# A change to a kernel

A Trainium2 kernel in Tile. Each change is traced through the code before it is run; then its result is given, and at the end why.

## The inputs

From the reference program:

~~~python
D_MODEL = 1024
BATCH = 1
SEQ = 256
DEPTH = 2
HEAD_DIM = 64
N_MIXERS = 2
DSW_GROUPS = ((128, 1), (512, 4), (2048, 16))
DSW_N_GROUPS = len(DSW_GROUPS)
DSW_HEADS_PER_GROUP = D_MODEL // (2 * HEAD_DIM)
DSW_HEADS = DSW_N_GROUPS * DSW_HEADS_PER_GROUP
DSW_OUT_WIDTH = DSW_HEADS_PER_GROUP * HEAD_DIM
MOBA_HEADS = D_MODEL // HEAD_DIM
MOBA_BLOCK = 256
MOBA_TOPK = 3
MOBA_Q_CHUNK = 32
D_FF = 4 * D_MODEL
REL_BUCKETS = 32
REL_MAX_DISTANCE = 2048
BIAS_HEADS = max(DSW_HEADS, MOBA_HEADS)
N_A_LAYERS = (DEPTH + 1) // 2
N_B_LAYERS = DEPTH // 2
EPS = 1e-6
NEG = -1e30
SCALE = HEAD_DIM ** -0.5
kernel_name = "hybrid_dilated_moba_sqrelu"
_drawn_inputs = setup_inputs
def setup_inputs(seed: int = 0) -> dict:
    key = jax.random.key(seed)
    ks = jax.random.split(key, 16)
    D = D_MODEL
    nrm = lambda k, shape, s: jax.random.normal(k, shape, jnp.float32) * s
    a_qkv_cols = 3 * DSW_HEADS * HEAD_DIM
    b_qkv_cols = 3 * MOBA_HEADS * HEAD_DIM
    return {
        "x": nrm(ks[0], (BATCH, SEQ, D), 1.0),
        "rel_bias": nrm(ks[1], (REL_BUCKETS, BIAS_HEADS), 0.3),
        "norm_mix": 1.0 + nrm(ks[2], (DEPTH, D), 0.02),
        "norm_ffn": 1.0 + nrm(ks[3], (DEPTH, D), 0.02),
        "a_w_qkv": nrm(ks[4], (N_A_LAYERS, D, a_qkv_cols), D ** -0.5),
        "a_q_gain": 1.0 + nrm(ks[5], (N_A_LAYERS, HEAD_DIM), 0.02),
        "a_k_gain": 1.0 + nrm(ks[6], (N_A_LAYERS, HEAD_DIM), 0.02),
        "a_w_o": nrm(ks[7], (N_A_LAYERS, DSW_OUT_WIDTH, D), DSW_OUT_WIDTH ** -0.5),
        "b_w_qkv": nrm(ks[8], (N_B_LAYERS, D, b_qkv_cols), D ** -0.5),
        "b_q_gain": 1.0 + nrm(ks[9], (N_B_LAYERS, HEAD_DIM), 0.02),
        "b_k_gain": 1.0 + nrm(ks[10], (N_B_LAYERS, HEAD_DIM), 0.02),
        "b_w_o": nrm(ks[11], (N_B_LAYERS, MOBA_HEADS * HEAD_DIM, D), (MOBA_HEADS * HEAD_DIM) ** -0.5),
        "ffn_w1": nrm(ks[12], (DEPTH, D, D_FF), D ** -0.5),
        "ffn_w2": nrm(ks[13], (DEPTH, D_FF, D), 0.5 * D_FF ** -0.5),
    }
def setup_inputs(seed=0):
    import zlib
    import numpy as np
    out = dict(_drawn_inputs(seed))
    spreads = {}
    factors = {'norm_mix': 5.769,
     'norm_ffn': 3.67,
     'a_q_gain': 8.0,
     'a_k_gain': 8.0,
     'b_q_gain': 8.0,
     'b_k_gain': 8.0}
    for name, (base, spread) in spreads.items():
        noise = np.random.default_rng([zlib.crc32(name.encode()), seed]).standard_normal(out[name].shape)
        drawn = base * np.exp(spread * noise) if base else spread * noise
        out[name] = __import__('jax').numpy.asarray(drawn.astype(out[name].dtype))
    for name, factor in factors.items():
        out[name] = (out[name] * factor).astype(out[name].dtype)
    return out
~~~

## The kernel

This version passes the check below. Lines that stand in the diff are not repeated here, as marked.

~~~python
import math
from contextlib import ExitStack
import numpy as np
import concourse.bass as bass
import concourse.tile as tile
from concourse import mybir
from concourse.masks import make_identity
from concourse._compat import with_exitstack
F32 = mybir.dt.float32
F32R = mybir.dt.float32r
AF = mybir.ActivationFunctionType
ALU = mybir.AluOpType
AX = mybir.AxisListType
P = 128
S = 256
NT = 2
D = 1024
HD = 64
DFF = 4096
REL_BUCKETS = 32
REL_MAX_DISTANCE = 2048
GROUPS = ((128, 1), (512, 4), (2048, 16))
NG = 3
HG = 8
HB = 16
EPS = 1e-6
NEG = -1e30
# ... lines 28 to 33 stand in the diff
    half = REL_BUCKETS // 2
    large = half + (np.log(np.maximum(n, 1) / half) / math.log(REL_MAX_DISTANCE / half) * half).astype(np.int64)
    bucket = np.where(n < half, n, np.minimum(large, REL_BUCKETS - 1))
    onehot = (np.arange(REL_BUCKETS)[:, None] == bucket[None, :]).astype(np.float32)
    mask_a = np.zeros((NG * HG, NV), np.float32)
    for g, (window, dil) in enumerate(GROUPS):
        ok = (dist >= 0) & (dist <= window) & (dist % dil == 0)
        mask_a[g * HG:(g + 1) * HG] = np.where(ok, 0.0, NEG)[None, :]
    mask_b = np.broadcast_to(np.where(dist >= 0, 0.0, NEG)[None, :], (HB, NV)).astype(np.float32)
    return onehot, mask_a, mask_b
@with_exitstack
def trunk(ctx, tc, x, rel_bias, norm_mix, norm_ffn, a_w_qkv, a_q_gain, a_k_gain, a_w_o,
          b_w_qkv, b_q_gain, b_k_gain, b_w_o, ffn_w1, ffn_w2, onehot, mask_a, mask_b, out):
    nc = tc.nc
    const = ctx.enter_context(tc.tile_pool(name="const", bufs=1))
    wp = ctx.enter_context(tc.tile_pool(name="wp", bufs=1))
    act = ctx.enter_context(tc.tile_pool(name="act", bufs=1))
    small = ctx.enter_context(tc.tile_pool(name="small", bufs=6))
    dram = ctx.enter_context(tc.tile_pool(name="dram", bufs=1, space=bass.MemoryType.DRAM))
    ps = ctx.enter_context(tc.tile_pool(name="ps", bufs=1, space=bass.MemoryType.PSUM))
# ... lines 54 to 89 stand in the diff
    st = {"dma": 0, "slice": 0, "first": 0, "beat": 0, "seq": 0}
# ... lines 91 to 100 stand in the diff
            return False
# ... lines 102 to 110 stand in the diff
        return True
    def weight(key, k):
        i = index[key, k // 2]
        while st["slice"] < 2 * i + k % 2 + 1:
            assert next_slice(), (key, k)
        return split[i][0][:, k % 2, :], split[i][1][:, k % 2, :]
    def used(key, k):
        done.add(index[key, k // 2])
        while st["first"] in done:
            st["first"] += 1
    def defer(beats, fn):
        st["seq"] += 1
        later.append((st["beat"] + beats, st["seq"], fn))
    def beat(n=1):
        for _ in range(n):
            st["beat"] += 1
            while True:
                due = sorted(e for e in later if e[0] <= st["beat"])
                if not due:
                    break
                later.remove(due[0])
                due[0][2]()
            if st["beat"] % 2 == 0:
                next_slice()
    def flush():
        while later:
            e = min(later)
            later.remove(e)
            e[2]()
    def mm3(acc, a, b, first, last):
        nc.tensor.matmul(acc, lhsT=a[0], rhs=b[0], start=first, stop=False)
# ... lines 142 to 158 stand in the diff
    rev = const.tile([P, P], F32, name="rev")
    nc.gpsimd.memset(rev, 0.0)
    nc.gpsimd.affine_select(out=rev, in_=rev, compare_op=ALU.not_equal, fill=1.0, base=-(P - 1),
                            pattern=[[1, P]], channel_multiplier=1)
    spread = const.tile([P, S + 1], F32, name="spread")
    nc.gpsimd.memset(spread, 0.0)
    nc.gpsimd.affine_select(out=spread, in_=spread, compare_op=ALU.not_equal, fill=1.0, base=1,
# ... lines 166 to 202 stand in the diff
        if layer == "a":
            for blk, (g, y, off) in enumerate(((0, 0, 0), (0, 1, 0), (1, 1, 0), (2, 1, 0), (0, 0, 1))):
                src = bass.AP(tensor=vdram_a.tensor, offset=vdram_a.offset + ((g * HG + 2 * p) * 2 + y) * 256 + off,
                              ap=[[1, P], [512, 2], [1, P]])
                nc.scalar.dma_start(b[:, :, blk * P:(blk + 1) * P], src)
        else:
            for c0, n, y in ((0, S, 0), (S, P, P)):
                src = bass.AP(tensor=vdram_b.tensor, offset=vdram_b.offset + 2 * p * NV + y,
                              ap=[[1, P], [NV, 2], [1, n]])
                nc.scalar.dma_start(b[:, :, c0:c0 + n], src)
        return b
    u = {}
    rstd = {}
    def norm_transpose(which, half, t, natural):
        if t == 0:
            u[half] = tuple(act.tile([P, 4, S], F32R, tag=f"u{half}{s}", bufs=1, name=f"u{s}_{which}_{half}")
                            for s in ("h", "l"))
        tp = bank("tp", f"ut_{which}_{half}_{t}")
# ... lines 221 to 241 stand in the diff
            for t in range(NT):
                for b in range(2):
                    c0 = P * t + 1 - b
                    nc.tensor.matmul(sp[:, t:t + 1], lhsT=spread[:, c0:c0 + P], rhs=ss[:, b:b + 1],
                                     start=b == 0, stop=b == 1)
            ss = sp[:, 0:NT]
        ms = small.tile([P, NT], F32, tag="ms", name=f"ms_{which}")
        nc.vector.tensor_scalar(ms, ss, 1.0 / D, EPS, op0=ALU.mult, op1=ALU.add)
        r = small.tile([P, NT], F32, tag="rstd", name=f"rstd_{which}")
        if which % 2:
            nc.vector.reciprocal(r, ms)
        else:
            nc.gpsimd.tensor_tensor(r, ms, mhalf[:, 0:NT], op=ALU.pow)
        for t in range(NT):
            rstd[t] = r[:, t:t + 1]
    def norm_half(which, half, natural=False, lead=2):
        for t in range(NT):
            defer(lead + t, lambda t=t: norm_transpose(which, half, t, natural))
        if half == 1:
            defer(lead + 4, lambda: norm_scale(which, natural))
# ... lines 262 to 281 stand in the diff
                    if t == 1 and k % 2:
                        used(key, k)
# ... lines 284 to 328 stand in the diff
            [(p, a, None) for p in range(npair) for a in range(2)]
        nst = len(steps) // npair
        bias, probs, turned, o, den, ob = {}, {}, {}, {}, {}, {}
        def blocks(a, t):
            if layer == "b":
                return [(1, None, 0), (1, None, 1), (0, None, 0)]
            own = [(t, g, t) for g in range(NG)]
# ... lines 336 to 354 stand in the diff
                den[p] = small.tile([P, NT, 2], F32, tag="den", name=f"den_{layer}_{p}")
                o[p] = bank("o", f"o_{layer}_{p}")
            nmax = small.tile([P, NT], F32, tag="nmax", name=f"nmax_{layer}_{n}")
            for qt in range(NT):
                mine = [i for i in range(len(bl)) if bl[i][0] == qt]
                if not mine:
                    continue
                lv = L[:, mine[0] * P:(mine[-1] + 1) * P]
                nc.vector.tensor_reduce(nmax[:, qt:qt + 1], lv, op=ALU.max, axis=AX.X, negate=True)
                nc.scalar.activation(lv, lv, AF.Exp, bias=nmax[:, qt:qt + 1], accum_out=den[p][:, qt, a:a + 1])
            probs[n] = L
            if n % nst == nst - 1 and p + 2 < npair:
                bias[p + 2] = load_bias(layer, p + 2)
        def turn(n):
            p, a, t = steps[n]
            w = len(blocks(a, t)) * P
# ... lines 371 to 377 stand in the diff
                nc.scalar.activation(pT[:, :w], tp[:, :w], AF.Copy)
        def weigh(n):
            p, a, t = steps[n]
            bl = blocks(a, t)
            for i, (qt, g, kt) in enumerate(bl):
                v = V[g if layer == "a" else p // 4]
                col = ((p % 4) * 2 + a) * HD
                nc.tensor.matmul(o[p][:, (qt * 2 + a) * HD:(qt * 2 + a + 1) * HD], lhsT=turned[n][:, i * P:(i + 1) * P],
                                 rhs=v[:, kt, col:col + HD], start=i == 0 or bl[i - 1][0] != qt,
                                 stop=i == len(bl) - 1 or bl[i + 1][0] != qt)
            if n % nst == nst - 1:
                rd = small.tile([P, 4], F32, tag="rd", name=f"rd_{layer}_{p}")
                nc.vector.reciprocal(rd, den[p].rearrange("p t i -> p (t i)"))
                z = ob[p] = act.tile([P, S], F32, tag="ob", bufs=2, name=f"ob_{layer}_{p}")
                nc.vector.tensor_tensor(z.rearrange("p (a d) -> p a d", d=HD),
                                        o[p][:, 0:S].rearrange("p (a d) -> p a d", d=HD),
                                        rd.unsqueeze(2).to_broadcast([P, 4, HD]), op=ALU.mult)
        def finish(p):
            if p % 4 == 0:
                oT[p // 4] = tuple(act.tile([P, 4, S], F32R, tag="ol", bufs=4, name=f"o{s}_{layer}_{p}") for s in "hl")
            tp = bank("tp", f"ot_{layer}_{p}")
            for t in range(NT):
                nc.tensor.transpose(out=tp[:, t * P:(t + 1) * P], in_=ob[p][:, t * P:(t + 1) * P], identity=rev)
            hi, lo = (z[:, p % 4, :] for z in oT[p // 4])
            i = tp[:, 0:S]
            if layer == "b":
                hi, lo = (z.rearrange("p (b t q) -> p t q b", b=2, t=2) for z in (hi, lo))
# ... lines 405 to 431 stand in the diff
                mm3(acc[t], (hi[:, k, q], lo[:, k, q]), weight(key, k),
                    hc == 0 and k == 0, hc == nhc - 1 and k == 3)
                if t == 1 and k % 2:
                    used(key, k)
                beat()
    def add_half(n, acc, scale=None):
        for t in range(NT):
            hs = h[:, t, n * 512:(n + 1) * 512]
            if scale is None:
                nc.vector.tensor_add(hs, acc[t], hs)
            else:
                nc.vector.scalar_tensor_tensor(hs, acc[t], scale[t], hs, op0=ALU.mult, op1=ALU.add)
    def ffn(i, after):
        hid, y = {}, {}
        def up(j):
            key = ("up", i, j)
            hh, hl = hid[j] = tuple(act.tile([P, 4, S], F32R, tag="ol", bufs=4, name=f"h{s}_{i}_{j}") for s in "hl")
            first = j == 0
# ... lines 450 to 456 stand in the diff
                defer(2, lambda: nc.scalar.activation(ho, r, AF.Copy))
                defer(3, lambda: nc.vector.tensor_sub(lo, r, ho.bitcast(F32)))
            for c, ks in [(c, r) for r in (range(4), range(4, 8)) for c in range(4)] if first else \
                    [(c, range(8)) for c in range(4)]:
                b, off = (c, 0) if first else (c // 2, c % 2 * S)
                if b not in banks:
                    banks[b] = bank("acc" if b < 2 else "o", f"up_{i}_{j}_{b}")
                o = banks[b][:, off:off + S]
                for k in ks:
                    whi, wlo = weight(key, k)
                    uh, ul = ux(k, slice(0, S))
                    cols = slice(c * P, (c + 1) * P)
                    nc.tensor.matmul(o, lhsT=whi[:, cols], rhs=uh, start=k == 0, stop=False)
                    nc.tensor.matmul(o, lhsT=whi[:, cols], rhs=ul, start=False, stop=False)
                    nc.tensor.matmul(o, lhsT=wlo[:, cols], rhs=uh, start=False, stop=k == 7)
                    if c == 3 and k % 2:
                        used(key, k)
                    if k % 2:
                        beat()
                if ks[-1] == 7 and first:
                    relu2(b, c, 1)
                elif ks[-1] == 7 and c % 2:
                    relu2(b, c - 1, 2)
        def down(j):
            hh, hl = hid[j]
            for n in range(2):
                key = ("down", i, j, n)
                if j == 0:
                    y[n] = [bank("so"[n], f"y_{i}_{n}_{t}") for t in range(NT)]
                for k in range(4):
                    for t in range(NT):
                        q = slice(t * P, (t + 1) * P)
                        mm3(y[n][t], (hh[:, k, q], hl[:, k, q]), weight(key, k), j == 0 and k == 0, j == 7 and k == 3)
                        if t == 1 and k % 2:
                            used(key, k)
                        beat()
                if j == 7:
                    after(n, y[n])
        up(0)
        for j in range(8):
            if j < 7:
                up(j + 1)
            down(j)
# ... lines 500 to 527 stand in the diff
    wo_group("b", 1, acc[1], 1, range(4), 2)
    add_half(1, acc[1])
    norm_half(3, 1)
    ov = out[0].rearrange("(p t) d -> p t d", t=NT)
    def to_out(n, y):
        for t in range(NT):
            hs = h[:, t, n * 512:(n + 1) * 512]
            nc.vector.scalar_tensor_tensor(hs, y[t], rstd[t], hs, op0=ALU.mult, op1=ALU.add)
            nc.sync.dma_start(ov[:, t, n * 512:(n + 1) * 512], hs)
    ffn(1, to_out)
    flush()
_INS = ["x", "rel_bias", "norm_mix", "norm_ffn", "a_w_qkv", "a_q_gain", "a_k_gain", "a_w_o",
        "b_w_qkv", "b_q_gain", "b_k_gain", "b_w_o", "ffn_w1", "ffn_w2"]
def kernel(**inputs):
    import concourse.bacc as _bacc
    from concourse.bass_utils import run_bass_kernel_spmd as _run
    nc = _bacc.Bacc("TRN2", target_bir_lowering=False, num_devices=1)
    arrays, args = {}, []
    def give(name, a):
        a = np.ascontiguousarray(a)
        arrays[f"in_{name}_dram"] = a
        args.append(nc.dram_tensor(f"in_{name}_dram", a.shape, mybir.dt.from_np(a.dtype), kind="ExternalInput").ap())
    for name in _INS:
        give(name, inputs[name])
    for name, a in zip(("onehot", "mask_a", "mask_b"), _constants()):
        give(name, a)
    args.append(nc.dram_tensor("out_0_dram", (1, S, D), F32, kind="ExternalOutput").ap())
    with tile.TileContext(nc) as tc:
        trunk(tc, *args)
    r = _run(nc, [arrays], core_ids=[0])
    return r.results[0]["out_0_dram"]
~~~

## The check

Each version is built for the chip and then run in the instruction-level simulator with its race detector on. The run must end, and the outputs must be finite and agree with the reference within bounds. A version can fail by a data race, a semaphore race, a deadlock, NaN or inf, wrong values, a read of memory that it has not written, or a refusal by the build. The simulator fills memory that was never written with NaN and refuses most reads of bytes that still belong to an earlier tile. Tile gives a tile its slot at its first write; tiles of one tag take their slots in the order in which the code first writes them, while other ready work may be reordered; a deadlock over slots is found when the kernel is built.

## Change 1, to the kernel above

~~~diff
--- before.py
+++ after.py
@@ -28,6 +28,7 @@
 NV = 512
 RAW = 5
 SPLIT = 7
+NPT = 10
 def _constants():
     dist = 255 - np.arange(NV)
     n = np.maximum(dist, 0)
@@ -54,36 +55,41 @@
     ctx.enter_context(tc.manual_schedule())
     def bank(tag, name):
         return ps.tile([P, 512], F32, tag=tag, bufs=2, name=name)
-    def work(name):
-        return act.tile([P, 512], F32, tag="work", bufs=10, name=name)
+    def work(tag, bufs, name):
+        return act.tile([P, 512], F32, tag=tag, bufs=bufs, name=name)
     units, index = [], {}
-    def plan(key, src, rows, cols):
+    def plan(key, src, rows, gain=None):
         for k in range(rows // 256):
             index[key, k] = len(units)
-            units.append(src[k * 256:(k + 1) * 256, cols])
-    order_a = [(w, c) for c in range(NG) for w in "qk"] + [("v", c) for c in range(NG)]
-    order_b = [(w, c) for c in range(2) for w in "qkv"]
-    def plan_qkv(layer, w, order, n):
-        for what, c in order:
-            col = "qkv".index(what) * n * 512 + c * 512
-            plan((layer, what, c), w, D, slice(col, col + 512))
+            units.append((src[k * 256:(k + 1) * 256], None if gain is None else gain + 2 * k))
+    order_a = [[(w, g, hf) for w, g in two] for hf in range(2)
+               for two in ((("q", 0), ("q", 1)), (("q", 2), ("k", 0)), (("k", 1), ("k", 2)))]
+    order_a += [[("v", 0, 0), ("v", 1, 0)], [("v", 2, 0), ("v", 2, 1)], [("v", 0, 1), ("v", 1, 1)]]
+    order_b = [[(w, c, 0), (w, c, 1)] for w, c in (("q", 0), ("k", 0), ("q", 1), ("k", 1), ("v", 0), ("v", 1))]
+    def plan_qkv(layer, w, order, n, gain):
+        for i, ((what, g, hf), (what2, g2, hf2)) in enumerate(order):
+            c0 = ("qkv".index(what) * n + g) * 512 + hf * 256
+            step = ("qkv".index(what2) * n + g2) * 512 + hf2 * 256 - c0
+            src = w[:, c0:c0 + 512] if step == 256 else \
+                w[:, c0 - hf * 256:c0 - hf * 256 + 2 * step].rearrange("k (a n) -> k a n", n=step)[:, :, hf * 256:hf * 256 + 256]
+            plan((layer, i), src, D, gain)
     def plan_ffn(i):
         def up(j):
-            plan(("up", i, j), ffn_w1[i], D, slice(j * 512, (j + 1) * 512))
+            plan(("up", i, j), ffn_w1[i][:, j * 512:(j + 1) * 512], D, 16 + 8 * i)
         up(0)
         for j in range(8):
             if j < 7:
                 up(j + 1)
             for n in range(2):
-                plan(("down", i, j, n), ffn_w2[i][j * 512:(j + 1) * 512], 512, slice(n * 512, (n + 1) * 512))
-    plan_qkv("a", a_w_qkv[0], order_a, NG)
+                plan(("down", i, j, n), ffn_w2[i][j * 512:(j + 1) * 512, n * 512:(n + 1) * 512], 512)
+    plan_qkv("a", a_w_qkv[0], order_a, NG, 0)
     for n in range(2):
-        plan(("wo", "a", n), a_w_o[0], 512, slice(n * 512, (n + 1) * 512))
+        plan(("wo", "a", n, 0), a_w_o[0][:, n * 512:(n + 1) * 512], 512)
     plan_ffn(0)
-    plan_qkv("b", b_w_qkv[0], order_b, 2)
+    plan_qkv("b", b_w_qkv[0], order_b, 2, 8)
     for hc in range(2):
         for n in range(2):
-            plan(("wo", "b", n, hc), b_w_o[0][hc * 512:(hc + 1) * 512], 512, slice(n * 512, (n + 1) * 512))
+            plan(("wo", "b", n, hc), b_w_o[0][hc * 512:(hc + 1) * 512, n * 512:(n + 1) * 512], 512)
     plan_ffn(1)
     raw, split = {}, {}
     done = set()
@@ -91,10 +97,20 @@
     later = []
     def next_dma():
         i = st["dma"]
-        if i < len(units):
-            raw[i] = wp.tile([P, 2, 512], F32, tag="raw", bufs=RAW, name=f"raw_{i}")
-            nc.sync.dma_start(raw[i], units[i].rearrange("(c p) n -> p c n", p=P))
-            st["dma"] += 1
+        if i >= len(units):
+            return
+        raw[i] = wp.tile([P, 2, 512], F32, tag="raw", bufs=RAW, name=f"raw_{i}")
+        src = units[i][0]
+        if len(src.shape) == 2:
+            src, dst = src.rearrange("(c p) n -> p c n", p=P), raw[i]
+        else:
+            src, dst = src.rearrange("(c p) a n -> p c a n", p=P), raw[i].rearrange("p c (a n) -> p c a n", a=2)
+        if i < 4 or len(src.shape) == 4:
+            for c in range(2):
+                nc.sync.dma_start(dst[:, c], src[:, c])
+        else:
+            nc.sync.dma_start(dst, src)
+        st["dma"] += 1
     def next_slice():
         i, c = divmod(st["slice"], 2)
         if i >= len(units) or i >= st["first"] + SPLIT:
@@ -102,9 +118,15 @@
         if c == 0:
             split[i] = (wp.tile([P, 2, 512], F32R, tag="hi", bufs=SPLIT, name=f"hi_{i}"),
                         wp.tile([P, 2, 512], F32R, tag="lo", bufs=SPLIT, name=f"lo_{i}"))
-        hi, lo = split[i]
-        nc.scalar.activation(hi[:, c, :], raw[i][:, c, :], AF.Copy)
-        nc.vector.tensor_sub(lo[:, c, :], raw[i][:, c, :], hi[:, c, :].bitcast(F32))
+        w, hi, lo = raw[i][:, c, :], split[i][0][:, c, :], split[i][1][:, c, :]
+        gain = units[i][1]
+        if gain is None:
+            nc.scalar.activation(hi, w, AF.Copy)
+            nc.vector.tensor_sub(lo, w, hi.bitcast(F32))
+        else:
+            g = gt[:, gain + c:gain + c + 1]
+            nc.scalar.activation(hi, w, AF.Copy, scale=g)
+            nc.vector.scalar_tensor_tensor(lo, w, g, hi.bitcast(F32), op0=ALU.mult, op1=ALU.subtract)
         st["slice"] += 1
         if c == 1:
             next_dma()
@@ -142,17 +164,15 @@
         nc.tensor.matmul(acc, lhsT=a[0], rhs=b[1], start=False, stop=False)
         nc.tensor.matmul(acc, lhsT=a[1], rhs=b[0], start=False, stop=last)
     h = const.tile([P, NT, D], F32, name="h")
+    xv = x[0].rearrange("(p t) d -> p t d", t=NT)
     gst = const.tile([36, P], F32, name="gst")
     nc.scalar.dma_start(gst[0:16, :], norm_mix.rearrange("l (c p) -> (l c) p", p=P))
-    nc.scalar.dma_start(gst[16:32, :], norm_ffn.rearrange("l (c p) -> (l c) p", p=P))
-    for i, g in enumerate((a_q_gain, a_k_gain, b_q_gain, b_k_gain)):
-        for j in range(2):
-            nc.scalar.dma_start(gst[32 + i:33 + i, j * HD:(j + 1) * HD], g)
-    xv = x[0].rearrange("(p t) d -> p t d", t=NT)
-    nc.sync.dma_start(h[:, 0, :], xv[:, 0, :])
-    next_dma()
-    nc.sync.dma_start(h[:, 1, :], xv[:, 1, :])
-    for _ in range(RAW - 1):
+    nc.sync.dma_start(h[:, 0, 0:512], xv[:, 0, 0:512])
+    nc.sync.dma_start(h[:, 1, 0:512], xv[:, 1, 0:512])
+    for _ in range(2):
+        next_dma()
+    nc.sync.dma_start(h[:, :, 512:], xv[:, :, 512:])
+    for _ in range(RAW - 2):
         next_dma()
     ident = const.tile([P, P], F32, name="ident")
     make_identity(nc, ident)
@@ -166,37 +186,52 @@
                             pattern=[[-1, S + 1]], channel_multiplier=2)
     mhalf = const.tile([P, 16], F32, name="mhalf")
     nc.gpsimd.memset(mhalf, -0.5)
-    gps = bank("tp", "gps")
-    nc.tensor.transpose(out=gps[:, 0:36], in_=gst, identity=ident[0:36, 0:36])
+    warm = const.tile([P, 1], F32, name="warm")
+    nc.scalar.activation(warm, ident[:, 0:1], AF.Exp)
     gt = const.tile([P, 36], F32, name="gt")
-    nc.vector.tensor_copy(gt, gps[:, 0:36])
     gqk = {}
-    for i, layer in enumerate("ab"):
-        gqk[layer] = const.tile([P, 1], F32, name=f"gqk_{layer}")
-        nc.vector.scalar_tensor_tensor(gqk[layer], gt[:, 32 + 2 * i:33 + 2 * i], HD ** -0.5,
-                                       gt[:, 33 + 2 * i:34 + 2 * i], op0=ALU.mult, op1=ALU.mult)
+    def gains(r0, r1, name):
+        gps = bank("tp", f"gps_{name}")
+        nc.tensor.transpose(out=gps[:, r0:r1], in_=gst[r0:r1, :], identity=ident[r0:r1, r0:r1])
+        nc.vector.tensor_copy(gt[:, r0:r1], gps[:, r0:r1])
+    gains(0, 16, "mix")
+    def other_gains():
+        rest = const.tile([20, P], F32, name="rest")
+        nc.scalar.dma_start(rest[0:16, :], norm_ffn.rearrange("l (c p) -> (l c) p", p=P))
+        for i, g in enumerate((a_q_gain, a_k_gain, b_q_gain, b_k_gain)):
+            src = bass.AP(tensor=g.tensor, offset=g.offset, ap=[[HD, 1], [0, 2], [1, HD]])
+            nc.scalar.dma_start(rest[16 + i:17 + i, :].rearrange("o (j d) -> o j d", j=2), src)
+        def turned():
+            gps = bank("tp", "gps_rest")
+            nc.tensor.transpose(out=gps[:, 0:20], in_=rest, identity=ident[0:20, 0:20])
+            nc.vector.tensor_copy(gt[:, 16:36], gps[:, 0:20])
+            for i, layer in enumerate("ab"):
+                gqk[layer] = const.tile([P, 1], F32, name=f"gqk_{layer}")
+                nc.vector.scalar_tensor_tensor(gqk[layer], gt[:, 32 + 2 * i:33 + 2 * i], HD ** -0.5,
+                                               gt[:, 33 + 2 * i:34 + 2 * i], op0=ALU.mult, op1=ALU.mult)
+        defer(6, turned)
     vdram_a = dram.tile([NG * HG, 2, NV // 2], F32, name="vdram_a")
     vdram_b = dram.tile([HB, NV], F32, name="vdram_b")
     def bias_vectors():
         rel = const.tile([REL_BUCKETS, NG * HG], F32, name="rel")
-        oh = const.tile([REL_BUCKETS, NV], F32, name="oh")
+        oh = work("pT", NPT, "oh")[:REL_BUCKETS]
         nc.scalar.dma_start(rel, rel_bias)
         nc.scalar.dma_start(oh, onehot)
         for layer, n, mask, dst in (("a", NG * HG, mask_a, vdram_a), ("b", HB, mask_b, vdram_b)):
-            mv = work(f"mv_{layer}")
+            mv = work("pT", NPT, f"mv_{layer}")
             nc.scalar.dma_start(mv[:n], mask)
             def vectors(layer=layer, n=n, dst=dst, mv=mv):
                 vps = bank("tp", f"vps_{layer}")
                 nc.tensor.matmul(vps[:n], lhsT=rel[:, :n], rhs=oh, start=True, stop=True)
-                vec = work(f"vec_{layer}")
+                vec = work("pT", NPT, f"vec_{layer}")
                 if layer == "a":
                     nc.vector.tensor_add(vec[:n].rearrange("r (b a) -> r a b", b=2),
                                          vps[:n].rearrange("r (a b) -> r a b", b=2),
                                          mv[:n].rearrange("r (a b) -> r a b", b=2))
-                    nc.sync.dma_start(dst.rearrange("r b a -> r (b a)"), vec[:n])
+                    nc.scalar.dma_start(dst.rearrange("r b a -> r (b a)"), vec[:n])
                 else:
                     nc.vector.tensor_add(vec[:n], vps[:n], mv[:n])
-                    nc.sync.dma_start(dst, vec[:n])
+                    nc.scalar.dma_start(dst, vec[:n])
             defer(8 if layer == "a" else 12, vectors)
     def load_bias(layer, p):
         b = act.tile([P, 2, 640], F32, tag="bias", bufs=2, name=f"bias_{layer}_{p}")
@@ -221,21 +256,18 @@
         for c in range(4):
             k = 4 * half + c
             nc.tensor.transpose(out=tp[:, c * P:(c + 1) * P], in_=h[:, t, k * P:(k + 1) * P], identity=ident)
-        row = (0, 2, 1, 3)[which] * 8 + 4 * half
         hi, lo = u[half]
-        for c in range(4):
-            g = gt[:, row + c:row + c + 1]
-            if natural:
-                a, b = (z[:, c, :].rearrange("p (q t) -> p t q", t=NT)[:, t, :] for z in (hi, lo))
-            else:
-                a, b = (z[:, c, t * P:(t + 1) * P] for z in (hi, lo))
-            i = tp[:, c * P:(c + 1) * P]
-            nc.scalar.activation(a, i, AF.Copy, scale=g)
-            nc.vector.scalar_tensor_tensor(b, i, g, a.bitcast(F32), op0=ALU.mult, op1=ALU.subtract)
+        i = tp.rearrange("p (c q) -> p c q", c=4)
+        if natural:
+            hi, lo = (z.rearrange("p c (q t) -> p t c q", t=NT)[:, t] for z in (hi, lo))
+        else:
+            hi, lo = (z[:, :, t * P:(t + 1) * P] for z in (hi, lo))
+        nc.scalar.activation(hi, i, AF.Copy)
+        nc.vector.tensor_sub(lo, i, hi.bitcast(F32))
     def norm_scale(which, natural):
         ss = small.tile([P, NT], F32, tag="ss", name=f"ss_{which}")
         for t in range(NT):
-            sq = act.tile([P, D], F32, tag="sq", bufs=1, name=f"sq_{which}_{t}")
+            sq = act.tile([P, D], F32, tag="junk", bufs=1, name=f"sq_{which}_{t}")
             nc.scalar.activation(sq, h[:, t, :], AF.Square, accum_out=ss[:, t:t + 1])
         if natural:
             sp = bank("tp", f"ssn_{which}")
@@ -262,20 +294,25 @@
     def ux(k, cols):
         hi, lo = u[k // 4]
         return hi[:, k % 4, cols], lo[:, k % 4, cols]
-    V, qkT, oT = {}, {}, {}
-    def project(layer, order, extra=None):
-        for n, (what, c) in enumerate(order):
-            key = (layer, what, c)
-            nm = f"{layer}{what}{c}"
-            acc = [bank("acc", f"acc_{nm}_{t}") for t in range(NT)] if n == 0 else [None, None]
+    V, T, oT = {}, {}, {}
+    def project(layer, order):
+        ng = NG if layer == "a" else 2
+        for what in "qk":
+            T[what] = act.tile([P, ng, 4, S], F32, tag=f"{what}T", bufs=1, name=f"{what}T_{layer}")
+        for g in range(ng):
+            V[g] = act.tile([P, NT, 512], F32, tag="v", bufs=3, name=f"v_{layer}{g}")
+        for n, pieces in enumerate(order):
+            key = (layer, n)
+            nm = f"{layer}{n}"
+            acc = {}
             passes = [(0, range(4)), (1, range(4)), (0, range(4, 8)), (1, range(4, 8))] if n == 0 else \
                 [(0, range(8)), (1, range(8))]
-            rs = None
-            if what != "v":
+            norms = pieces[0][0] != "v"
+            if norms:
                 rs = act.tile([P, NT, 8], F32, tag="rs", bufs=3, name=f"rs_{nm}")
             zs = {}
             for t, ks in passes:
-                if acc[t] is None:
+                if t not in acc:
                     acc[t] = bank("acc", f"acc_{nm}_{t}")
                 for k in ks:
                     mm3(acc[t], ux(k, slice(t * P, (t + 1) * P)), weight(key, k), k == 0, k == 7)
@@ -284,45 +321,45 @@
                     beat()
                 if ks[-1] != 7:
                     continue
-                if what == "v":
-                    if t == 0:
-                        V[c] = act.tile([P, NT, 512], F32, tag="v", bufs=3, name=f"v_{nm}")
-                    nc.scalar.activation(V[c][:, t, :], acc[t], AF.Copy, scale=rstd[t])
+                if not norms:
+                    for i, (_, g, hf) in enumerate(pieces):
+                        nc.scalar.activation(V[g][:, t, hf * S:(hf + 1) * S], acc[t][:, i * S:(i + 1) * S],
+                                             AF.Copy, scale=rstd[t])
                     continue
-                z = zs[t] = work(f"z_{nm}_{t}")
+                z = zs[t] = work("z", 4, f"z_{nm}_{t}")
                 nc.scalar.activation(z, acc[t], AF.Copy, scale=rstd[t])
                 def squares(z=z, t=t, rs=rs, nm=nm):
-                    sq = work(f"hsq_{nm}_{t}")
+                    sq = act.tile([P, D], F32, tag="junk", bufs=1, name=f"hsq_{nm}_{t}")[:, :512]
                     nc.scalar.activation(sq, z, AF.Square)
                     nc.vector.tensor_reduce(rs[:, t, :], sq.rearrange("p (h d) -> p h d", d=HD), op=ALU.add, axis=AX.X)
                 defer(1, squares)
-            if what != "v":
-                head_norm(layer, what, c, nm, rs, zs)
-    def head_norm(layer, what, c, nm, rs, zs):
+            if norms:
+                head_norm(layer, pieces, nm, rs, zs)
+    def head_norm(layer, pieces, nm, rs, zs):
         box = {}
         def scale():
             nc.vector.tensor_scalar(rs, rs, 1.0 / HD, EPS, op0=ALU.mult, op1=ALU.add)
             r = box["r"] = act.tile([P, NT, 8], F32, tag="r", bufs=3, name=f"r_{nm}")
             nc.gpsimd.tensor_tensor(r, rs, mhalf.rearrange("p (a b) -> p a b", a=NT), op=ALU.pow)
-            qkT[what, c] = act.tile([P, 4, S], F32, tag="qk", bufs=6, name=f"T_{nm}")
         def normed(t):
             z = zs[t].rearrange("p (h d) -> p h d", d=HD)
             nc.vector.tensor_tensor(z, z, box["r"][:, t, :].unsqueeze(2).to_broadcast([P, 8, HD]), op=ALU.mult)
         def turned(t):
             tp = bank("tp", f"t_{nm}_{t}")
-            turn = rev if what == "q" else ident
-            for pr in range(4):
-                nc.tensor.transpose(out=tp[:, pr * P:(pr + 1) * P], in_=zs[t][:, pr * P:(pr + 1) * P], identity=turn)
-            o = qkT[what, c][:, :, t * P:(t + 1) * P]
-            i = tp.rearrange("p (a q) -> p a q", q=P)
-            if what == "k":
-                nc.vector.tensor_copy(o, i)
-            else:
-                nc.scalar.activation(o, i, AF.Copy, scale=gqk[layer])
+            for i in range(4):
+                nc.tensor.transpose(out=tp[:, i * P:(i + 1) * P], in_=zs[t][:, i * P:(i + 1) * P],
+                                    identity=rev if pieces[i // 2][0] == "q" else ident)
+            for i, (what, g, hf) in enumerate(pieces):
+                o = T[what][:, g, 2 * hf:2 * hf + 2, t * P:(t + 1) * P]
+                p = tp[:, i * S:(i + 1) * S].rearrange("p (a q) -> p a q", a=2)
+                if what == "k":
+                    nc.vector.tensor_copy(o, p)
+                else:
+                    nc.scalar.activation(o, p, AF.Copy, scale=gqk[layer])
         defer(2, scale)
         for t in range(NT):
             defer(9 + t, lambda t=t: normed(t))
-            defer(12 + t, lambda t=t: turned(t))
+            defer(11 + t, lambda t=t: turned(t))
     def attend(layer):
         npair = 4 if layer == "a" else 8
         steps = [(p, a, t) for p in range(npair) for a in range(2) for t in range(NT)] if layer == "a" else \
@@ -336,19 +373,15 @@
             return own + [(0, 0, 1)] if t == 0 else [(1, 0, 0)] + own
         def logits(n):
             p, a, t = steps[n]
-            if n % nst == 0:
-                if p == 0:
-                    bias[0] = load_bias(layer, 0)
-                    bias[1] = load_bias(layer, 1)
             sp = bank("s", f"s_{layer}_{n}")
-            L = work(f"L_{layer}_{n}")
+            L = work("L", 3, f"L_{layer}_{n}")
             bl = blocks(a, t)
             w = len(bl) * P
             rows = slice(a * HD, (a + 1) * HD)
             for i, (qt, g, kt) in enumerate(bl):
                 c, pr = (g, p) if layer == "a" else (p // 4, p % 4)
-                nc.tensor.matmul(sp[:, i * P:(i + 1) * P], lhsT=qkT["q", c][rows, pr, qt * P:(qt + 1) * P],
-                                 rhs=qkT["k", c][rows, pr, kt * P:(kt + 1) * P], start=True, stop=True)
+                nc.tensor.matmul(sp[:, i * P:(i + 1) * P], lhsT=T["q"][rows, c, pr, qt * P:(qt + 1) * P],
+                                 rhs=T["k"][rows, c, pr, kt * P:(kt + 1) * P], start=True, stop=True)
             off = P if layer == "a" and t == 0 else 0
             nc.vector.tensor_add(L[:, :w], sp[:, :w], bias[p][:, a, off:off + w])
             if n % nst == 0:
@@ -371,7 +404,7 @@
             tp = bank("tp", f"pt_{layer}_{n}")
             for i in range(w // P):
                 nc.tensor.transpose(out=tp[:, i * P:(i + 1) * P], in_=probs[n][:, i * P:(i + 1) * P], identity=ident)
-            pT = turned[n] = work(f"pT_{layer}_{n}")
+            pT = turned[n] = work("pT", NPT, f"pT_{layer}_{n}")
             if layer == "b" and n % 2:
                 nc.vector.tensor_copy(pT[:, :w], tp[:, :w])
             else:
@@ -405,27 +438,13 @@
                 i = i.rearrange("p (t q b) -> p t q b", t=2, b=2)
             nc.scalar.activation(hi, i, AF.Copy)
             nc.vector.tensor_sub(lo, i, hi.bitcast(F32))
-        work_list = []
-        for n in range(-2, len(steps) + 2):
-            piece = []
-            if n + 2 < len(steps):
-                piece.append(lambda n=n: logits(n + 2))
-            if n >= 2 and (n - 2) % nst == nst - 1:
-                piece.append(lambda n=n: finish(steps[n - 2][0]))
-            if 0 <= n < len(steps):
-                piece.append(lambda n=n: turn(n))
-            if 1 <= n <= len(steps):
-                piece.append(lambda n=n: weigh(n - 1))
-            work_list.append(piece)
-        return work_list
-    def run_pieces(pieces, beats):
-        for piece in pieces:
-            for fn in piece:
-                fn()
-            beat(beats)
+        def first_bias():
+            for p in range(2):
+                bias[p] = load_bias(layer, p)
+        return first_bias, logits, turn, weigh, finish
     def wo_group(layer, n, acc, hc, ks, nhc):
         for k in ks:
-            key = ("wo", "a", n) if layer == "a" else ("wo", "b", n, hc)
+            key = ("wo", layer, n, hc)
             for t in range(NT):
                 q = slice(t * P, (t + 1) * P)
                 hi, lo = oT[hc]
@@ -450,7 +469,7 @@
             banks = {}
             def relu2(b, c0, n):
                 w = n * S
-                r = work(f"r_{i}_{j}_{b}")[:, :w]
+                r = work("z", 4, f"r_{i}_{j}_{b}")[:, :w]
                 nc.scalar.activation(r, banks[b][:, :w], AF.Relu)
                 ho, lo = (z[:, c0:c0 + n, :].rearrange("p c q -> p (c q)") for z in (hh, hl))
                 defer(1, lambda: nc.vector.tensor_mul(r, r, r))
@@ -500,28 +519,46 @@
     for half in range(2):
         for t in range(NT):
             norm_transpose(0, half, t, False)
-    norm_scale(0, False)
-    bias_vectors()
+    defer(3, lambda: norm_scale(0, False))
+    defer(4, other_gains)
+    defer(5, bias_vectors)
+    def place(layer, logit_at, turn_at, weigh_at):
+        first_bias, logits, turn, weigh, finish = attend(layer)
+        nst = 4 if layer == "a" else 2
+        defer(30 if layer == "a" else 2, first_bias)
+        for n in range(16):
+            defer(logit_at(n), lambda n=n: logits(n))
+            defer(turn_at(n), lambda n=n: turn(n))
+            defer(weigh_at(n), lambda n=n: weigh(n))
+            if n % nst == nst - 1:
+                defer(weigh_at(n) + 2, lambda n=n: finish(n // nst))
+    place("a", lambda n: 64 + 7 * n if n < 8 else 113 + 4 * (n - 8),
+          lambda n: 70 + 7 * n if n < 8 else 118 + 4 * (n - 8),
+          lambda n: 129 + 2 * n if n < 8 else 144 + n - 8)
     project("a", order_a)
-    run_pieces(attend("a"), 2)
-    acc = {0: [bank("acc", f"wo_a_0_{t}") for t in range(NT)], 1: [bank("s", f"wo_a_1_{t}") for t in range(NT)]}
-    for n in range(2):
-        wo_group("a", n, acc[n], 0, range(3), 1)
+    acc = {0: [bank("acc", f"wo_a_0_{t}") for t in range(NT)]}
+    wo_group("a", 0, acc[0], 0, [0, 1], 1)
+    acc[1] = [bank("s", f"wo_a_1_{t}") for t in range(NT)]
+    wo_group("a", 1, acc[1], 0, [0, 1], 1)
+    wo_group("a", 0, acc[0], 0, [2], 1)
     wo_group("a", 0, acc[0], 0, [3], 1)
     add_half(0, acc[0])
     norm_half(1, 0, lead=1)
-    wo_group("a", 1, acc[1], 0, [3], 1)
+    wo_group("a", 1, acc[1], 0, [2, 3], 1)
     add_half(1, acc[1])
     norm_half(1, 1)
     def to_second(n, y):
         add_half(n, y, rstd)
         norm_half(2, n, natural=True, lead=3 if n == 0 else 2)
     ffn(0, to_second)
+    place("b", lambda n: 48 + 4 * n if n < 8 else 80 + 3 * (n - 8),
+          lambda n: 53 + 4 * n if n < 8 else 84 + 3 * (n - 8),
+          lambda n: 81 + 2 * n if n < 8 else max(98 + n - 8, 86 + 3 * (n - 8)))
     project("b", order_b)
-    run_pieces(attend("b"), 2)
-    acc = {0: [bank("acc", f"wo_b_0_{t}") for t in range(NT)], 1: [bank("s", f"wo_b_1_{t}") for t in range(NT)]}
-    for n in range(2):
-        wo_group("b", n, acc[n], 0, range(4), 2)
+    acc = {0: [bank("acc", f"wo_b_0_{t}") for t in range(NT)]}
+    wo_group("b", 0, acc[0], 0, range(4), 2)
+    acc[1] = [bank("s", f"wo_b_1_{t}") for t in range(NT)]
+    wo_group("b", 1, acc[1], 0, range(4), 2)
     wo_group("b", 0, acc[0], 1, range(4), 2)
     add_half(0, acc[0])
     norm_half(3, 0, lead=3)
~~~

### Trace

1. Inventory, in diff order.
- `NPT = 10`: slot count for tag "pT".
- `work(tag, bufs, name)`: one "work" tag of 10 splits into "z" (4), "L" (3), "pT" (10).
- `plan`, `order_a`, `plan_qkv`: a weight unit may hold two 256-column pieces and carries a gain column.
- `next_dma`: per-c DMAs for the first four units and for 4-D sources.
- `next_slice`: gain folded into hi and lo through `gt`.
- Preamble: x loaded in three DMAs, `gst` filled in rows 0:16 only, `gains`, `other_gains` with `rest`.
- `bias_vectors`: `oh` moves to "pT", stores move to the ACT queue.
- `norm_transpose`: whole-bank split without gain. `sq` tag becomes "junk".
- `project`/`head_norm`: tiles `T["q"]`, `T["k"]`, `V[g]` written in halves; `turned` at 11+t.
- `attend`: returns functions; `place` defers them to beat numbers; main order of `wo_group` changes.

2. Column slices. Entry 1 of `order_a` is (q,2,0),(k,0,0): c0 = 1024, step = 3*512 - 1024 = 512, so columns 1024:1280 and 1536:1792. Entry 8 is (v,0,1),(v,1,1): c0 = 6*512 + 256 = 3328, step 512, slice 3072:4096 rearranged with n=512 and cut at 256:512. Entry 7 has step 256 and takes the plain slice. The 4-D source is sent per c, so each DMA has three dims. These are right.

3. Gains. Do the columns match the old rows? The old row was `(0, 2, 1, 3)[which] * 8`; the new bases are 0 (mix 0), 16 (ffn 0), 8 (mix 1), 24 (ffn 1), and unit k covers chunks 2k and 2k+1 through `gain + 2 * k` and `+ c`. They match. `gt[:, 0:16]` is written by `gains(0, 16, "mix")` before any slice. `gt[:, 16:36]` and `gqk` are written by `turned` at beat 4+6 = 10; the first `gqk` use is entry 0's turn at 16+11 = 27, and ffn units are far behind. `rest` rows 0:16 and 16:20 are all loaded before the transpose. Closed.

4. Space, since growth is visible. Wp: raw 20 KiB, hi 28, lo 28. Act: u 16, ol 16, v 12, T 24, work tags 34, junk 4, bias 10, ob 2. That is 194 KiB = 198656 bytes. Const: h 8192, gst, ident, rev and rest 2048, spread about 1056, the rest about 416, so about 11712. rs and r 384; small, padded to 32 bytes, about 1152. Sum about 211904 against about 208 KiB, the usable figure the Trainium skill's SBUF page gives. It fits with about 1 KiB left, provided that no unprinted tile adds to it.

5. Beats of project "a". `place` runs at beat 0, as `beat()` has not yet been called. Each entry calls `beat()` once per k in its passes: 2*8 = 16, or 4*4 = 16 for entry 0. Nine entries end at beats 16, 32, ..., 144. A pass's consumer is emitted after its last `beat()`: the code leaves the k loop, tests `if ks[-1] != 7`, and only then issues the activation.

6. Logits against T. Entries 0..2 (hf 0) end at 48; the last `turned` is at 48+12 = 60, and `logits(0)` is at 64. Entries 3..5 end at 96, `turned` at 108, and `logits(8)` is at 113. First bias at 30 follows the vector stores at 13 and 17; the DRAM tile orders them. Closed.

7. "L" with 3 slots: logits(7) and logits(8) both fall at 113, logits(9) at 117, turn(8) at 118, turn(7) at 119, logits(10) at 121. Three are live at most. "z" with 4: entry n's two tiles are turned 11 and 12 beats after the entry ends, before the second z of entry n+1 at 16. Fits.

8. "pT" with 10 slots: can it lock? Turns 0..7 fall at 70..119, 8 at 118, 9 at 122, 10 at 126; weigh(0) is at 129. At 126 an eleventh tile is wanted, so ACT holds at pT 10 until weigh(0) on PE. What does PE need in between? Entry 7's t=1 matmuls go to an acc bank freed at beat 112. Entry 8's first matmul uses a bank freed by the activation at 120, and its hi/lo slices run about four ahead of need. weigh(0) reads `V[2][:, 0]` (beat 120) and `V[0][:, 1, 0:64]` (beat 112). None of it lies behind the held ACT instruction. At 130, turn(11) waits for weigh(1), which needs `V[2][:, 1]` from ACT after pT 10, itself freed by weigh(0). No cycle arises in per-engine order; how `manual_schedule` treats it is not shown.

9. Weigh against V, first half. Entries 6 and 7 end at 112 and 128. Entry 7's t=1 activation is emitted after beat 128's call and weigh(0) is in beat 129's call. The first trip is one beat clear. Steps 0..7 have p = 0 or 1, so col is at most 192 and lies in the hf 0 half.

10. Weigh, second half. `144 + n - 8` gives weigh(8) beat 144. Step 8 is p=2, a=0, t=0, so col = (2*2+0)*64 = 256, the hf 1 half. `own + [(0, 0, 1)]` gives blocks (0,0,0), (0,1,0), (0,2,0), (0,0,1); the last has g=0, kt=1. Its operand is `v[:, kt, col:col + HD]` = `V[0][:, 1, 256:320]`.
Who writes those bytes? Only entry 8, ("v",0,1), at t=1: `V[g][:, t, hf * S:(hf + 1) * S]` from `acc[1]`. Entry 8's t=0 pass takes beats 129..136, its t=1 pass beats 137..144. The `beat()` after k=7 is beat 144, and its loop `e[0] <= st["beat"]` runs weigh(8) there, inside the call. The activation comes after the call returns.
So the matmul reads a range of V[0] that no instruction has yet written in program order. Tracking of dependencies sees a read followed by a write, so the activation is made to follow the matmul rather than the reverse. `V[0]` is the first tile in its slot, so the range holds nothing written earlier.

11. Is the same slip elsewhere? weigh(9) at 145 comes after project has returned, so its operands exist. In layer b project ends at 96; v0 ends at 80 and weigh(0) is at 81; weigh(8) is at max(98, 86) = 98. Those are clear.
Finishes in "a" are at 137, 145, 149, 153; `wo_group` emits k=1 at beat 146, k=2 at 152, k=3 at 154. Each follows its finish.

12. Weighing. Step 10 is fixed by the beat count on every schedule: a read before the write of the same bytes. Its NaN would also reach the output, but the unwritten read comes first. The eleventh pT tile of step 8 is a lesser possibility of deadlock, and the space sum is tight but fits. The forecast is a read of never-written memory at weigh(8) of layer "a".

Verdict before the run: it reads memory that it has not written, or goes out of bounds (chance of passing: 7 in 100).

### Result

The version read memory that it had not written, or went out of bounds.

~~~text
RuntimeError: Attempt to read data for sbuf tensor v_a0_154 (id: 25) accessed memory that's uninitialized
~~~

## Trying a fix

Step 10 found this fault: `v_a0_154` is layer a's `V[0]`, whose columns 256:320 at `kt` 1 are read by weigh(8) at beat 144, before the last activation. The repair holds weigh(8) until beat 145; step 11 clears the other weighs, so their beats stay.

~~~diff
--- before.py
+++ after.py
@@ -535,5 +535,5 @@
     place("a", lambda n: 64 + 7 * n if n < 8 else 113 + 4 * (n - 8),
           lambda n: 70 + 7 * n if n < 8 else 118 + 4 * (n - 8),
-          lambda n: 129 + 2 * n if n < 8 else 144 + n - 8)
+          lambda n: 129 + 2 * n if n < 8 else max(145, 144 + n - 8))
     project("a", order_a)
     acc = {0: [bank("acc", f"wo_a_0_{t}") for t in range(NT)]}
~~~

Beat 145 is called inside `wo_group`, after `project` has issued the last V activation. weigh(8) then runs before weigh(9) in that beat by sequence number. weigh(11) and weigh(15) stay at 147 and 151, so finishes stay at 149 and 153, ahead of k=2 and k=3. No tile is added. Layer b had not been reached, so a hidden fault there is the main remaining risk. Chance of passing: 88 in 100.

The patched version passed the check.

The run confirms that holding weigh(8) until beat 145 closes the read and that no second fault that the check finds stood behind it in layer "b"; the patched version was not run on a chip. The patch cures the fault by moving weigh(8) one beat later: it now shares beat 145 with weigh(9). The cause credits step 11 with "the other weighs", but layer "a"'s first eight are cleared by step 9.

## Why change 1 failed

The deciding rule comes from the code: `beat()` runs due work inside the call, so a deferred reader must fall on a later beat than the one after which its producer is emitted. The parent kernel kept to it by calling `run_pieces(attend("a"), 2)` only after `project`.

A chip would be harmed (not run): Tile takes dependencies from the emitted order, so the matmul precedes the activation and multiplies leftover SBUF bytes into `o[2]`.

The trace in hindsight. Steps 5 and 10 hold and decided the case.

Step 8 rested partly on the unprinted behaviour of `manual_schedule` and on slices running "about four ahead". Its doubt about the eleventh pT tile is settled by the patched version: turn(10) at 126 and weigh(0) at 129 are unchanged there, and it builds and ends. Step 4's sum was about 1 KiB below the limit; the same tiles fit in the patched version. Neither suspected fault shows there.

To carry over. When work is moved to fixed beat numbers, compare each reader's beat with the place where its producer is emitted. If the producer follows the last `beat()` of a loop, a reader deferred to that same beat or an earlier one comes first.
